# A change to a kernel

A Trainium2 kernel in Tile for eight cores. Each change is traced through the code before it is run; then its result is given, and at the end why.

## The inputs

From the reference program:

~~~python
D_MODEL = 2048
BATCH = 1
SEQ = 512
DEPTH = 1
CONV_WIDTH = D_MODEL // 2
CONV_K = 3
HEAD_DIM = 128
ATTN_WIDTH = D_MODEL // 2
N_HEADS = ATTN_WIDTH // HEAD_DIM
D_FF = 4 * D_MODEL
BLOCK_Q = 128
EPS = 1e-6
SPLIT_SIZES = (CONV_WIDTH, CONV_WIDTH, CONV_WIDTH,
               ATTN_WIDTH, ATTN_WIDTH, ATTN_WIDTH,
               N_HEADS, D_MODEL, D_MODEL)
IN_COLS = sum(SPLIT_SIZES)
SPLIT_POINTS = tuple(int(v) for v in np.cumsum(SPLIT_SIZES)[:-1])
kernel_name = "hybrid_conv_fox_gated_block"
_drawn_inputs = setup_float32
def setup_float32(seed: int = 0) -> dict:
    key = jax.random.key(0)
    ks = jax.random.split(key, 14)
    nrm = jax.random.normal
    x = nrm(ks[0], (BATCH, SEQ, D_MODEL), jnp.float32)
    g_mix = 1.0 + 0.02 * nrm(ks[1], (DEPTH, D_MODEL), jnp.float32)
    w_in = nrm(ks[2], (DEPTH, D_MODEL, IN_COLS), jnp.float32) * D_MODEL ** -0.5
    b_f = 2.0 + 0.5 * nrm(ks[3], (DEPTH, N_HEADS), jnp.float32)
    b_gate = 0.02 * nrm(ks[4], (DEPTH, 2 * D_MODEL), jnp.float32)
    conv_w = nrm(ks[5], (DEPTH, CONV_K, CONV_WIDTH), jnp.float32) * CONV_K ** -0.5
    w_conv_out = nrm(ks[6], (DEPTH, CONV_WIDTH, D_MODEL), jnp.float32) * CONV_WIDTH ** -0.5
    w_attn_out = nrm(ks[7], (DEPTH, ATTN_WIDTH, D_MODEL), jnp.float32) * ATTN_WIDTH ** -0.5
    w_mix_out = nrm(ks[8], (DEPTH, D_MODEL, D_MODEL), jnp.float32) * D_MODEL ** -0.5
    g_mlp = 1.0 + 0.02 * nrm(ks[9], (DEPTH, D_MODEL), jnp.float32)
    w_ff1 = nrm(ks[10], (DEPTH, D_MODEL, D_FF), jnp.float32) * D_MODEL ** -0.5
    w_ff2 = nrm(ks[11], (DEPTH, D_FF, D_MODEL), jnp.float32) * D_FF ** -0.5
    g_final = 1.0 + 0.02 * nrm(ks[12], (D_MODEL,), jnp.float32)
    return {"x": x, "g_mix": g_mix, "w_in": w_in, "b_f": b_f, "b_gate": b_gate,
            "conv_w": conv_w, "w_conv_out": w_conv_out, "w_attn_out": w_attn_out,
            "w_mix_out": w_mix_out, "g_mlp": g_mlp, "w_ff1": w_ff1, "w_ff2": w_ff2,
            "g_final": g_final}
def setup_float32(seed=0):
    import zlib
    import numpy as np
    out = dict(_drawn_inputs(seed))
    spreads = {}
    factors = {'g_mix': 2.867, 'b_gate': 8.0, 'g_mlp': 11.716, 'g_final': 8.474}
    for name, (base, spread) in spreads.items():
        noise = np.random.default_rng([zlib.crc32(name.encode()), seed]).standard_normal(out[name].shape)
        drawn = base * np.exp(spread * noise) if base else spread * noise
        out[name] = __import__('jax').numpy.asarray(drawn.astype(out[name].dtype))
    for name, factor in factors.items():
        out[name] = (out[name] * factor).astype(out[name].dtype)
    return out
def setup_inputs():
    return {k: jnp.asarray(v).astype(jnp.bfloat16) for k, v in setup_float32(0).items()}
~~~

## The kernel

This version passes the check below.

~~~python
from contextlib import ExitStack
import concourse.bass as bass
from concourse import mybir
BF = mybir.dt.bfloat16
F32 = mybir.dt.float32
ACT = mybir.ActivationFunctionType
ALU = mybir.AluOpType
ET = mybir.EngineType
AX = mybir.AxisListType
C8 = ("core_a", "core_b", "hbm")
GROUPS = [list(range(8))]
D, S, KT = 2048, 512, 16
EPS = 1e-6
RD = D ** -0.5
NEG = -1e30
NLE = "natural_log_exp_and_others"
SYNC = mybir.DependencyInfo(mybir.DependencyClass.Sync, mybir.DependencyReason.DATA)
def input_shard_spec():
    return {
        "x": (None, C8, None),
        "b_f": (None, C8),
        "conv_w": (None, None, C8),
        "w_conv_out": (None, None, C8),
        "w_attn_out": (None, None, C8),
        "w_mix_out": (None, None, C8),
        "g_mlp": (None, C8),
        "w_ff1": (None, None, C8),
    }
def kernel(tc, ins, outs):
    nc = tc.nc
    out = outs[0]
    x = ins["x"][0]
    w_in = ins["w_in"][0].rearrange("(k p) c -> p k c", p=128)
    with (
        tc.sbuf_pool(name="const", bufs=1) as cp,
        tc.sbuf_pool(name="wts", bufs=1) as wp,
        tc.sbuf_pool(name="act", bufs=1) as ap,
        tc.sbuf_pool(name="tmp", bufs=3) as tp,
        tc.psum_pool(name="mm", bufs=1) as mmp,
        tc.psum_pool(name="att", bufs=4) as atp,
        tc.manual_schedule(engines={ET.PE, ET.Activation, ET.DVE, ET.SP}),
    ):
        banks = [mmp.tile([128, 512], F32, name=f"bank{i}") for i in range(4)]
        turn = iter(range(10**6))
        def bank():
            return banks[next(turn) % 4]
        def after(dma, ins):
            tc.add_manual_dep(dma.ins, ins.ins.name, SYNC, reason="load paced by compute")
        head = ap.tile([128, 4, 1024], BF, name="head", tag="gm0")
        xs = head[:, 0]
        vrow = cp.tile([16, 128], BF, name="vrow")
        vrow2 = cp.tile([9, 128], BF, name="vrow2")
        for i in range(2):
            cols = slice(256 * i, 256 * i + 256)
            nc.sync.dma_start(out=xs.rearrange("p (j c) -> p j c", j=2)[:, :, cols],
                              in_=x.rearrange("t (h j c) -> (t h) j c", h=2, j=2)[:, :, cols])
            if i == 0:
                nc.sync.dma_start(out=vrow[:], in_=ins["g_mix"][0].rearrange("(k p) -> k p", p=128))
        apid = nc.scalar.partition_id()
        pid = nc.sync.partition_id()
        def load_in(name, off, width, n, step=KT):
            t = wp.tile([128, KT, width], BF, name=name, tag="w8" if n == 256 else "w4", bufs=2 if n == 256 else 6)
            for k in range(0, KT, step):
                loads.append(nc.sync.dma_start(out=t[:, k:k + step, 0:n], in_=w_in[:, k:k + step, bass.ds(pid * n + off, n)]))
            return t
        loads = []
        wgc = wp.tile([128, KT, 256], BF, name="wgc", tag="w8", bufs=2)
        def load_gc(eng, pid, q):
            return eng.dma_start(out=wgc[:].rearrange("p (j q) c -> p j q c", q=4)[:, :, q, :],
                                 in_=w_in.rearrange("p (j q) c -> p j q c", q=4)[:, :, q, bass.ds(pid * 256 + 6152, 256)])
        for q in range(2):
            load_gc(nc.scalar, apid, q)
        nc.scalar.preload_act_table_set(NLE)
        bf_c = cp.tile([128, 1], BF, name="bf_c")
        gfin = cp.tile([128, 256], BF, name="gfin")
        xw = ap.tile([128, 2 * D], BF, name="xw", tag="gm1")[0:64, 0:D]
        idb = cp.tile([128, 128], BF, name="idb")
        nc.gpsimd.memset(idb[:], 0.0)
        nc.gpsimd.affine_select(out=idb[:], in_=idb[:], compare_op=ALU.not_equal, fill=1.0, base=0,
                                pattern=[[-1, 128]], channel_multiplier=1)
        idf = cp.tile([128, 128], F32, name="idf")
        onef = cp.tile([128, 128], F32, name="onef")
        upf = cp.tile([128, 128], F32, name="upf")
        bones = cp.tile([128, 128], BF, name="bones")
        pairs = cp.tile([128, 128], F32, name="pairs")
        zb = cp.tile([128, 512], BF, name="zb")
        epsc = cp.tile([128, 1], F32, name="epsc")
        nc.vector.memset(zb[:], 0.0)
        red2 = cp.tile([128, 64], F32, name="red2")
        nc.vector.tensor_reduce(out=red2[:], in_=idb[:].rearrange("p (t h) -> p t h", h=2), axis=AX.X, op=ALU.add)
        nc.vector.tensor_copy(pairs[:].rearrange("p (t h) -> p t h", h=2),
                              red2[:].unsqueeze(2).to_broadcast([128, 64, 2]))
        nc.vector.memset(epsc[:], EPS)
        nc.gpsimd.tensor_copy(idf[:], idb[:])
        nc.gpsimd.memset(onef[:], 1.0)
        nc.gpsimd.affine_select(out=upf[:], in_=onef[:], compare_op=ALU.is_ge, fill=0.0, base=0,
                                pattern=[[1, 128]], channel_multiplier=-1)
        def open_group(dsts):
            group = ExitStack()
            cc = group.enter_context(tc.collective(replica_groups=GROUPS, shared_outs=dsts, sems=len(dsts)))
            return group, cc, iter(cc.sems)
        def gather(grp, dst, src, pattern="R p f -> S p R f", **kw):
            _, cc, sems = grp
            s = next(sems)
            inc = cc.remote_dma_broadcast_einops(dst, src, remote_sem=s, repeat=pattern, **kw)
            cc.wait_inc(s, inc, acquire=[dst])
        def alltoall(grp, dst, src, pattern, sizes):
            _, cc, sems = grp
            s = next(sems)
            inc = cc.remote_dma_broadcast_einops(dst, src, remote_sem=s, rearrange=pattern, sizes=sizes)
            cc.wait_inc(s, inc, acquire=[dst])
        hT = ap.tile([128, 8, 8, 2, 64], BF, name="hT", tag="hx")
        ORDER = [0, 4, 1, 5, 2, 6, 3, 7]
        r1b = ap.tile([128, S], F32, name="r1b")
        r1s = ap.tile([128, S], F32, name="r1s")
        xo = ap.tile([64, 8, 256], BF, name="xo")
        g0 = open_group([*(hT[:, i] for i in range(8)), r1b[:], xo[:]])
        def rstd(o, ms):
            t = tp.tile([128, 1], F32, name="lnv", tag="lnv")
            nc.scalar.activation(out=t[:], in_=ms, func=ACT.Ln, bias=epsc[:])
            nc.scalar.activation(out=o, in_=t[:], func=ACT.Exp, scale=-0.5)
        vecs = cp.tile([128, 16], F32, name="vecs")
        ss1 = cp.tile([128, 1], F32, name="ss1")
        r1 = cp.tile([128, 1], F32, name="r1")
        def keep_busy(n, w=512):
            warm = bank()
            for _ in range(n):
                nc.tensor.matmul(warm[:, 0:w], lhsT=zb[:, 0:128], rhs=zb[:, 0:w], start=True, stop=True)
        keep_busy(5)
        vps = atp.tile([128, 16], BF, name="vps", tag="att")
        nc.tensor.transpose(vps[:], vrow[:], idb[0:16, 0:16])
        nc.vector.tensor_copy(vecs[:], vps[:])
        nc.scalar.activation(out=head[:, 1], in_=xs, func=ACT.Square, scale=RD, accum_out=ss1[:])
        evac = []
        for i, c in enumerate(ORDER):
            ps = atp.tile([128, 128], BF, name="ps", tag="att")
            nc.tensor.transpose(ps[:], xs[:, c * 128:(c + 1) * 128], idb[:])
            own = head[:, 2, i * 128:(i + 1) * 128].rearrange("p (h t) -> p h t", h=2)
            evac.append(nc.vector.tensor_tensor(
                out=own, in0=ps[:].rearrange("p (t h) -> p h t", h=2),
                in1=vecs[:].rearrange("p (h c) -> p h c", h=2)[:, :, c:c + 1].to_broadcast([128, 2, 64]), op=ALU.mult))
            gather(g0, hT[:, i], own, "R p h t -> S p R h t")
            keep_busy(1, 128)
        rps = atp.tile([128, 1], F32, name="rps", tag="att")
        nc.tensor.matmul(rps[:], lhsT=pairs[:], rhs=ss1[:], start=True, stop=True)
        keep_busy(1)
        rstd(r1[:], rps[:])
        red = cp.tile([128, 16], F32, name="red")
        nc.vector.tensor_reduce(out=red[:], in_=idf[:].rearrange("p (c t) -> p t c", c=8), axis=AX.X, op=ALU.add)
        nc.vector.tensor_copy(bones[:].rearrange("p (c t) -> p c t", c=8),
                              red[:].unsqueeze(1).to_broadcast([128, 8, 16]))
        for q in (2, 3):
            after(load_gc(nc.sync, pid, q), evac[2])
        wq = load_in("wq", 3072, 128, 128, 4)
        after(loads[0], evac[7])
        for h in range(2):
            nc.sync.dma_start(
                out=vrow2[5 + 2 * h:7 + 2 * h, :],
                in_=ins["b_gate"][0][bass.ds(pid * 256 + h * D, 256)].rearrange("(m p) -> m p", p=128))
        nc.sync.dma_start(out=vrow2[0:2, :], in_=ins["g_mlp"][0].rearrange("(k p) -> k p", p=128))
        nc.sync.dma_start(out=vrow2[2:5, :], in_=ins["conv_w"][0])
        with nc.allow_non_contiguous_dma(reason="small"):
            nc.sync.dma_start(out=bf_c[:], in_=ins["b_f"][:, :].to_broadcast([128, 1]))
        wk = load_in("wk", 4096, 128, 128, 8)
        wv = load_in("wv", 5120, 130, 128)
        with nc.allow_non_contiguous_dma(reason="one column"):
            nc.sync.dma_start(out=wv[:, :, 128:129], in_=w_in[:, :, bass.ds(pid + 6144, 1)])
        crow = cp.tile([128, 128], BF, name="crow")
        selb = cp.tile([128, 4, 128], BF, name="selb")
        parts = cp.tile([128, 4], F32, name="parts")
        nc.vector.memset(crow[:], 0.0)
        nc.vector.tensor_reduce(out=parts[:], in_=idf[:, 0:96].rearrange("p (s t) -> p t s", s=3)[:, 0:4, :], axis=AX.X, op=ALU.add)
        nc.vector.tensor_copy(selb[:], parts[:].unsqueeze(2).to_broadcast([128, 4, 128]))
        bff = cp.tile([128, 1], F32, name="bff")
        vec2 = cp.tile([128, 9], F32, name="vec2")
        gmf, convf, bgf = vec2[:, 0:2], vec2[:, 2:5], vec2[:, 5:9]
        def proj(w, lo, t0=0, n=512, hook=(-1, None)):
            ps = bank()
            for k in range(KT):
                if k == hook[0]:
                    hook[1]()
                i, j = ORDER.index(k % 8), k // 8
                last = nc.tensor.matmul(ps[:, 0:n], lhsT=w[:, k, lo:lo + 128],
                                        rhs=hT[:, i, t0 // 64:(t0 + n) // 64, j, :], start=(k == 0), stop=(k == KT - 1))
            return ps, last
        gates = ap.tile([128, 4, S], F32, name="gates", tag="gu")
        def gate_out(ps, g, t0, n):
            t = tp.tile([128, S], F32, name="gt", tag="gt", bufs=2)
            nc.vector.tensor_tensor(out=t[:, 0:n], in0=ps[:, 0:n], in1=r1b[:, t0:t0 + n], op=ALU.mult)
            nc.scalar.activation(out=gates[:, g, t0:t0 + n], in_=t[:, 0:n], func=ACT.Sigmoid, bias=bgf[:, g:g + 1])
        hs = [ap.tile([128, 4, 2, S], BF, name=f"hs{i}", tag="t8", bufs=2) for i in range(2)]
        early = [bank() for m in range(2)]
        for i, c in enumerate(ORDER):
            for m in range(2):
                for j in range(2):
                    nc.tensor.matmul(early[m][:], lhsT=wgc[:, 8 * j + c, m * 128:(m + 1) * 128], rhs=hT[:, i, :, j, :],
                                     start=(i + j == 0), stop=(i + j == 8))
            nc.vector.tensor_copy(hs[i // 4][:, i % 4].rearrange("p j (r t) -> p r j t", r=8), hT[:, i])
        dgr = cp.tile([128, 64], F32, name="dgr")
        nc.vector.tensor_scalar(out=dgr[:], in0=idf[:].rearrange("p (t h) -> p t h", h=2)[:, :, 0], scalar1=r1[:],
                                scalar2=None, op0=ALU.mult)
        rown = cp.tile([128, 64], F32, name="rown")
        def send_r1():
            rrow = atp.tile([128, 64], F32, name="rrow", tag="att")
            nc.tensor.matmul(rrow[:], lhsT=onef[:], rhs=dgr[:], start=True, stop=True)
            sent = nc.scalar.copy(out=rown[:], in_=rrow[:])
            gather(g0, r1b[:].rearrange("p (r t) -> p r t", r=8), rown[:], "R p t -> S p R t")
            after(nc.sync.dma_start(out=xw, in_=x), sent)
            alltoall(g0, xo[:], xw, "R t (S f) -> S t R f", dict(S=8, R=8))
            g0[0].close()
        qT = ap.tile([128, S], BF, name="qT")
        kT = ap.tile([128, S], BF, name="kT")
        pq, _ = proj(wq, 0)
        v2 = atp.tile([128, 9], BF, name="v2", tag="att")
        nc.tensor.transpose(v2[:], vrow2[:], idb[0:9, 0:9])
        nc.vector.tensor_copy(vec2[:], v2[:])
        nc.vector.tensor_copy(bff[:], bf_c[:])
        pk, _ = proj(wk, 0, hook=(4, send_r1))
        wcc = load_in("wcc", 1024, 128, 128)
        ra = tp.tile([128, 256], F32, name="ra", tag="s1", bufs=5)
        nc.vector.tensor_scalar(out=ra[0:4, 0:128], in0=r1b[0:4, 0:128], scalar1=idf[0:4, 0:1], scalar2=None, op0=ALU.mult)
        for b in range(1, 4):
            nc.vector.scalar_tensor_tensor(out=ra[0:4, 0:128], in0=r1b[0:4, b * 128:(b + 1) * 128], scalar=idf[0:4, b:b + 1],
                                           in1=ra[0:4, 0:128], op0=ALU.mult, op1=ALU.add)
        for m in range(2):
            gate_out(early[m], m, 0, 512)
        nc.scalar.preload_act_table_set(NLE)
        r1c = cp.tile([128, 4], F32, name="r1c")
        v = ap.tile([128, 4, 128], BF, name="v")
        fl = cp.tile([128, 4], F32, name="fl")
        def values(b, ps):
            for i, c in enumerate(ORDER):
                for j in range(2):
                    nc.tensor.matmul(ps[:, 0:129], lhsT=hs[i // 4][:, i % 4, j, b * 128:(b + 1) * 128],
                                     rhs=wv[:, 8 * j + c, 0:129], start=(i + j == 0), stop=(i + j == 8))
        def values_out(b, ps):
            nc.vector.tensor_scalar(out=fl[:, b:b + 1], in0=ps[:, 128:129], scalar1=r1c[:, b:b + 1], scalar2=bff[:],
                                    op0=ALU.mult, op1=ALU.add)
            nc.vector.tensor_scalar(out=v[:, b, :], in0=ps[:, 0:128], scalar1=r1c[:, b:b + 1], scalar2=None, op0=ALU.mult)
        pv = [atp.tile([128, 512], F32, name="pv", tag="att") for b in range(2)] + [bank() for b in range(2)]
        values(0, pv[0])
        values(1, pv[1])
        rcp = atp.tile([128, 4], F32, name="rcp", tag="att")
        nc.tensor.matmul(rcp[:], lhsT=ra[0:4, 0:128], rhs=idf[0:4, 0:4], start=True, stop=True)
        sent = nc.vector.tensor_copy(r1c[:], rcp[:])
        wcv = load_in("wcv", 2048, 128, 128)
        after(loads[-1], sent)
        wcb = load_in("wcb", 0, 128, 128)
        wga = load_in("wga", 8200, 256, 256)
        wbr = wp.tile([128, 32, 256], BF, name="wbr", tag="wbr")
        wco, wao, wmx = wbr[:, 0:8], wbr[:, 8:16], wbr[:, 16:32]
        nc.sync.dma_start(out=wco, in_=ins["w_conv_out"][0].rearrange("(k p) c -> p k c", p=128))
        nc.sync.dma_start(out=wao, in_=ins["w_attn_out"][0].rearrange("(k p) c -> p k c", p=128))
        nc.sync.dma_start(out=wmx, in_=ins["w_mix_out"][0].rearrange("(k p) c -> p k c", p=128))
        gown = cp.tile([128, 256], BF, name="gown")
        nc.sync.dma_start(out=gown[:], in_=ins["g_final"][bass.ds(pid * 256, 256)].unsqueeze(0).to_broadcast([128, 256]))
        wf1 = [wp.tile([128, 16, 256], BF, name=f"wf1_{a}", tag="f1", bufs=4) for a in range(4)]
        wf1s = ins["w_ff1"][0].rearrange("(k p) (a c) -> p a k c", p=128, a=4)
        def load_f1(i):
            a, k = i // 2, i % 2 * 8
            return nc.sync.dma_start(out=wf1[a][:, k:k + 8, :], in_=wf1s[:, a, k:k + 8, :])
        for i in range(3):
            load_f1(i)
        values_out(0, pv[0])
        values_out(1, pv[1])
        nc.vector.tensor_tensor(out=qT[:], in0=pq[:], in1=r1b[:], op=ALU.mult)
        values(2, pv[2])
        values_out(2, pv[2])
        values(3, pv[3])
        values_out(3, pv[3])
        ga_all = [ap.tile([128, 8, 512], BF, name=f"ga_all{h}", tag=f"gm{h}") for h in range(2)]
        mg_all = [ap.tile([128, 2, 8, 256], BF, name=f"mg_all{h}", tag="t8", bufs=2) for h in range(2)]
        mg = [ap.tile([128, 512], BF, name=f"mg{h}") for h in range(2)]
        h2 = [ap.tile([128, 512], BF, name=f"h2{h}") for h in range(2)]
        x2t = ap.tile([128, 4, 256], BF, name="x2t")
        x2r = ap.tile([128, 4, 256], BF, name="x2r")
        g1 = open_group([ga_all[0][:], ga_all[1][:]])
        nabs = cp.tile([128, 4], F32, name="nabs")
        nc.vector.scalar_tensor_tensor(out=nabs[:], in0=fl[:], scalar=-1.0, in1=fl[:], op0=ALU.mult, op1=ALU.min)
        nc.vector.tensor_tensor(out=kT[:], in0=pk[:], in1=r1b[:], op=ALU.mult)
        ef = cp.tile([128, 4], F32, name="ef")
        nc.scalar.activation(out=ef[:], in_=nabs[:], func=ACT.Exp)
        lf = cp.tile([128, 4], F32, name="lf")
        nc.scalar.activation(out=lf[:], in_=ef[:], func=ACT.Ln, bias=1.0)
        logf = cp.tile([128, 4], F32, name="logf")
        nc.vector.scalar_tensor_tensor(out=logf[:], in0=fl[:], scalar=0.0, in1=lf[:], op0=ALU.min, op1=ALU.subtract)
        pref = cp.tile([128, 4], F32, name="pref")
        nc.vector.memset(pref[:, 0:1], 0.0)
        for j in range(1, 4):
            nc.vector.tensor_tensor(out=pref[:, j:j + 1], in0=pref[:, j - 1:j], in1=logf[:, j - 1:j], op=ALU.add)
        nc.vector.tensor_tensor(out=r1s[:], in0=r1b[:], in1=r1b[:], op=ALU.mult)
        ca = [ap.tile([128, 2, 256], BF, name=f"ca{h}") for h in range(2)]
        ncb = ap.tile([128, S], F32, name="ncb")
        scale = float(128) ** -0.5
        def scores(bs):
            mid = []
            for b in bs:
                w = 128 * (b + 1)
                sp = atp.tile([128, 512], F32, name="sp", tag="att")
                nc.tensor.matmul(sp[:, 0:w], lhsT=qT[:, b * 128:(b + 1) * 128], rhs=kT[:, 0:w], start=True, stop=True)
                lg = tp.tile([128, 512], F32, name="lg", tag="lg", bufs=2)
                if b:
                    nc.vector.scalar_tensor_tensor(out=lg[:, 0:w - 128], in0=sp[:, 0:w - 128], scalar=scale, in1=ncb[:, 0:w - 128],
                                                   op0=ALU.mult, op1=ALU.add)
                nc.vector.scalar_tensor_tensor(out=lg[:, w - 128:w], in0=sp[:, w - 128:w], scalar=scale, in1=ncm[:, b, :],
                                               op0=ALU.mult, op1=ALU.add)
                nmx = tp.tile([128, 1], F32, name="nmx", tag="nmx")
                nc.vector.tensor_reduce(out=nmx[:], in_=lg[:, 0:w], axis=AX.X, op=ALU.max, negate=True)
                pe = tp.tile([128, 512], F32, name="pe", tag="pe", bufs=2)
                sm = tp.tile([128, 1], F32, name="sm", tag="sm")
                nc.scalar.activation(out=pe[:, 0:w], in_=lg[:, 0:w], func=ACT.Exp, bias=nmx[:], accum_out=sm[:])
                mid.append((w, pe, sm))
            out = []
            for w, pe, sm in mid:
                rs = tp.tile([128, 1], F32, name="rs", tag="rs")
                nc.vector.reciprocal(out=rs[:], in_=sm[:])
                pb = tp.tile([128, 512], BF, name="pb", tag="pb", bufs=2)
                nc.vector.tensor_scalar(out=pb[:, 0:w], in0=pe[:, 0:w], scalar1=rs[:], scalar2=None, op0=ALU.mult)
                out.append(pb)
            return out
        def weigh_t(b, pb):
            pt = atp.tile([128, 4, 128], BF, name="pt", tag="att")
            for j in range(b + 1):
                nc.tensor.transpose(pt[:, j, :], pb[:, j * 128:(j + 1) * 128], idb[:])
            pts = tp.tile([128, 4, 128], BF, name="pts", tag="pts", bufs=2)
            nc.vector.tensor_copy(pts[:, 0:b + 1, :], pt[:, 0:b + 1, :])
            return pts
        def weigh_v(b, pts):
            op = atp.tile([128, 512], F32, name="op", tag="att")
            for j in range(b + 1):
                last = nc.tensor.matmul(op[:, 0:128], lhsT=v[:, j, :], rhs=pts[:, j, :], start=(j == 0), stop=(j == b))
            nc.scalar.copy(out=ca[b // 2][:, 1, (b % 2) * 128:(b % 2 + 1) * 128], in_=op[:, 0:128])
            return last
        def running_sum():
            cps = atp.tile([128, 512], F32, name="cps", tag="att")
            nc.tensor.matmul(cps[0:4, 0:128], lhsT=logf[:], rhs=upf[:], start=True, stop=False)
            nc.tensor.matmul(cps[0:4, 0:128], lhsT=pref[:], rhs=onef[:], start=False, stop=True)
            rest = tp.tile([128, 2, 128], F32, name="rest", tag="lg", bufs=2)
            midp = tp.tile([128, 128], BF, name="midp", tag="pb", bufs=2)
            nc.vector.tensor_scalar(out=crow[0:4], in0=cps[0:4, 0:128], scalar1=-1.0, scalar2=None, op0=ALU.mult)
            nc.vector.scalar_tensor_tensor(out=rest[0:4, 0, :], in0=cps[0:4, 0:128], scalar=-1.0, in1=crow[0:4],
                                           op0=ALU.mult, op1=ALU.subtract)
            nc.vector.tensor_copy(midp[0:4], rest[0:4, 0, :])
            nc.vector.tensor_tensor(out=crow[64:68], in0=rest[0:4, 0, :], in1=midp[0:4], op=ALU.subtract)
            nc.vector.tensor_copy(crow[32:36], midp[0:4])
        pcc, _ = proj(wcc, 0, hook=(8, running_sum))
        tcc = tp.tile([128, S], F32, name="tcc", tag="gt", bufs=2)
        bc = atp.tile([128, 512], F32, name="bc", tag="att")
        for j in range(4):
            nc.tensor.matmul(bc[:, j * 128:(j + 1) * 128], lhsT=selb[:, j, :], rhs=crow[:], start=True, stop=True)
        nc.vector.tensor_copy(ncb[:], bc[:])
        ncm = tp.tile([128, 4, 128], F32, name="ncm", tag="gt", bufs=2)
        for b in range(4):
            nc.gpsimd.affine_select(out=ncm[:, b, :], in_=ncb[:, b * 128:(b + 1) * 128], compare_op=ALU.is_ge, fill=NEG,
                                    base=0, pattern=[[-1, 128]], channel_multiplier=1)
        pb0, pb1 = scores((0, 1))
        nc.vector.tensor_tensor(out=tcc[:], in0=pcc[:], in1=r1s[:], op=ALU.mult)
        u = ap.tile([128, S + 2], F32, name="u")
        nc.vector.memset(u[:, 0:2], 0.0)
        y = ap.tile([128, S], F32, name="y")
        pcv, _ = proj(wcv, 0)
        p0 = weigh_t(0, pb0)
        p1 = weigh_t(1, pb1)
        pb2, pb3 = scores((2, 3))
        nc.vector.tensor_tensor(out=u[:, 2:S + 2], in0=pcv[:], in1=tcc[:], op=ALU.mult)
        nc.vector.tensor_scalar(out=y[:], in0=u[:, 0:S], scalar1=convf[:, 0:1], scalar2=None, op0=ALU.mult)
        for j in (1, 2):
            nc.vector.scalar_tensor_tensor(out=y[:], in0=u[:, j:S + j], scalar=convf[:, j:j + 1], in1=y[:],
                                           op0=ALU.mult, op1=ALU.add)
        nc.vector.tensor_tensor(out=y[:], in0=y[:], in1=r1b[:], op=ALU.mult)
        pcb, _ = proj(wcb, 0)
        weigh_v(0, p0)
        weigh_v(1, p1)
        p2 = weigh_t(2, pb2)
        p3 = weigh_t(3, pb3)
        for h in range(2):
            nc.vector.tensor_tensor(out=ca[h][:, 0, :], in0=pcb[:, h * 256:(h + 1) * 256],
                                    in1=y[:, h * 256:(h + 1) * 256], op=ALU.mult)
        gather(g1, ga_all[0][:], ca[0][:].rearrange("p a t -> p (a t)"))
        ga0, _ = proj(wga, 0)
        weigh_v(2, p2)
        lpv = weigh_v(3, p3)
        gather(g1, ga_all[1][:], ca[1][:].rearrange("p a t -> p (a t)"))
        gate_out(ga0, 2, 0, 512)
        ga1, _ = proj(wga, 128)
        gate_out(ga1, 3, 0, 512)
        nc.scalar.preload_act_table_set(NLE)
        after(load_f1(3), lpv)
        after(load_f1(4), lpv)
        g1[0].close()
        x2_t = ap.tile([128, 2, 2, 8, 256], BF, name="x2_t", tag="hx")
        g2 = open_group([mg_all[0][:, 0], mg_all[0][:, 1], mg_all[1][:, 0], mg_all[1][:, 1],
                         x2_t[:, 0, 0], x2_t[:, 0, 1], x2_t[:, 1, 0], x2_t[:, 1, 1], x2r[:]])
        for h in range(2):
            for m in range(2):
                br = []
                for a, w in ((0, wco), (1, wao)):
                    ps = bank()
                    for k in range(8):
                        last = nc.tensor.matmul(ps[:, 0:256], lhsT=w[:, k, m * 128:(m + 1) * 128],
                                                rhs=ga_all[h][:, k, a * 256:(a + 1) * 256], start=(k == 0), stop=(k == 7))
                    t = tp.tile([128, 256], F32, name="brt", tag="s1", bufs=5)
                    nc.vector.tensor_tensor(out=t[:], in0=ps[:, 0:256], in1=gates[:, 2 * a + m, h * 256:(h + 1) * 256],
                                            op=ALU.mult)
                    br.append(t)
                last = nc.vector.tensor_tensor(out=mg[h][:, m * 256:(m + 1) * 256], in0=br[0][:], in1=br[1][:], op=ALU.add)
                gather(g2, mg_all[h][:, m], mg[h][:, m * 256:(m + 1) * 256])
            after(load_f1(5 + h), last)
        xbs = []
        for h in range(2):
            pss = [bank() for m in range(2)]
            for m in range(2):
                for i in range(4):
                    nc.tensor.matmul(pss[m][:, i * 64:(i + 1) * 64], lhsT=xo[:, 4 * h + i, m * 128:(m + 1) * 128],
                                     rhs=idb[0:64, 0:64], start=(i == 0), stop=False)
            for m in range(2):
                ps = pss[m]
                for k in range(KT):
                    last = nc.tensor.matmul(ps[:, 0:256], lhsT=wmx[:, k % 8 * 2 + k // 8, m * 128:(m + 1) * 128],
                                            rhs=mg_all[h][:, k // 8, k % 8, :],
                                            start=False, stop=(k == KT - 1))
                fed = nc.vector.tensor_scalar(out=h2[h][:, m * 256:(m + 1) * 256], in0=ps[:, 0:256], scalar1=gmf[:, m:m + 1],
                                        scalar2=None, op0=ALU.mult)
                xb = tp.tile([128, 256], BF, name="xb", tag="xb", bufs=4)
                nc.scalar.copy(out=xb[:], in_=ps[:, 0:256])
                xbs.append((h, m, xb))
                gather(g2, x2_t[:, h, m], h2[h][:, m * 256:(m + 1) * 256])
            if h == 0:
                after(load_f1(7), fed)
        def residual_rows():
            for h, m, xb in xbs:
                pt = atp.tile([128, 2, 128], BF, name="x2p", tag="att")
                for i in range(2):
                    nc.tensor.transpose(pt[:, i, :], xb[:, i * 128:(i + 1) * 128], idb[:])
                nc.vector.tensor_copy(x2t[:, 2 * h:2 * h + 2, m * 128:(m + 1) * 128], pt[:])
            alltoall(g2, x2r[:], x2t[:], "R (S t) b f -> S (R t) b f", dict(S=8, R=8, t=16))
            g2[0].close()
        uT = ap.tile([128, 4, 8, 128], BF, name="uT", tag="gu")
        def up(f, h):
            ps = bank()
            for k in range(KT):
                nc.tensor.matmul(ps[:, 0:256], lhsT=wf1[f // 2][:, k % 8 * 2 + k // 8, (f % 2) * 128:(f % 2 + 1) * 128],
                                 rhs=x2_t[:, h, k // 8, k % 8, :],
                                 start=(k == 0), stop=(k == KT - 1))
            t = tp.tile([128, 2, 128], F32, name="rl", tag="s1", bufs=5)
            nc.scalar.activation(out=t[:].rearrange("p b t -> p (b t)"), in_=ps[:, 0:256], func=ACT.Relu)
            nc.vector.tensor_tensor(out=uT[:, 2 * h:2 * h + 2, f, :], in0=t[:], in1=t[:], op=ALU.mult)
        wf2s = ins["w_ff2"][0].rearrange("(k p) c -> p k c", p=128)
        wf2, wf2c = [], []
        for i in range(4):
            t = wp.tile([128, 1, D], BF, name=f"wf2_{i}", tag="w4", bufs=6)
            d = nc.sync.dma_start(out=t[:], in_=wf2s[:, bass.ds(pid * 8 + i, 1), :])
            if i == 0:
                after(d, fed)
            wf2.append(t[:, 0, :])
        for i in range(2):
            t = wp.tile([128, 2, D], BF, name=f"wf2_{4 + i}", tag="w8", bufs=2)
            nc.sync.dma_start(out=t[:], in_=wf2s[:, bass.ds(pid * 8 + 4 + 2 * i, 2), :])
            wf2 += [t[:, 0, :], t[:, 1, :]]
        for c in range(8):
            nc.sync.dma_start(out=gfin[16 * c:16 * c + 16, :],
                              in_=ins["g_final"][c * 256:(c + 1) * 256].unsqueeze(0).to_broadcast([16, 256]))
        def load_columns(a):
            t = wp.tile([128, 16, 256], BF, name=f"wf2c_{a}", tag="f1", bufs=4)
            for k in (0, 8):
                nc.sync.dma_start(out=t[:, k:k + 8, :], in_=wf2s[:, 16 * a + k:16 * a + k + 8, bass.ds(pid * 256, 256)])
            wf2c.append(t)
        ss = cp.tile([128, 4], F32, name="ss")
        r2 = cp.tile([128, 4], F32, name="r2")
        ssp = cp.tile([128, 1], F32, name="ssp")
        ssg = cp.tile([128, 8], F32, name="ssg")
        r2c = cp.tile([128, 1], F32, name="r2c")
        r2s = cp.tile([128, 1], F32, name="r2s")
        x2h = tp.tile([128, 256], BF, name="x2h", tag="xb", bufs=4)
        x2l = tp.tile([128, 256], BF, name="x2l", tag="xb", bufs=4)
        def inverse(o, ms):
            t = tp.tile([128, 4], F32, name="ms", tag="ms")[:, 0:o.shape[1]]
            nc.vector.tensor_scalar(out=t, in0=ms, scalar1=EPS, scalar2=None, op0=ALU.add)
            nc.vector.reciprocal(out=o, in_=t)
        def squares(o, i, scale=RD):
            sq = tp.tile([128, 256], F32, name="sq", tag="s1", bufs=5)
            nc.scalar.activation(out=sq[:, 0:i.shape[1]], in_=i, func=ACT.Square, scale=scale, accum_out=o)
        parts_of = {}
        def split(key, sums):
            part = tp.tile([128, 2, 4], BF, name="part", tag="part")[:, :, 0:sums.shape[1]]
            nc.vector.tensor_copy(part[:, 0], sums)
            nc.vector.tensor_tensor(out=part[:, 1], in0=sums, in1=part[:, 0], op=ALU.subtract)
            parts_of[key] = part
        def over_chunks(o, key):
            for i in range(2):
                nc.tensor.matmul(o, lhsT=bones[:], rhs=parts_of[key][:, i], start=(i == 0), stop=(i == 1))
        def mlp_scale():
            pss = atp.tile([128, 8], F32, name="pss", tag="att")
            over_chunks(pss[:, 0:4], "mlp")
            inverse(r2[:], pss[:, 0:4])
            sc = cp.tile([128, 1], F32, name="sc")
            nc.vector.tensor_reduce(out=sc[:], in_=ssg[:], axis=AX.X, op=ALU.add)
            inverse(r2c[:], sc[:])
            nc.vector.tensor_scalar(out=r2s[:], in0=r2c[:], scalar1=RD, scalar2=None, op0=ALU.mult)
            nc.vector.tensor_scalar(out=sc[:], in0=sc[:], scalar1=EPS, scalar2=None, op0=ALU.add)
            x2s = tp.tile([128, 256], F32, name="x2s", tag="s1", bufs=5)
            nc.vector.tensor_scalar(out=x2s[:], in0=x2t[:, 3, :], scalar1=sc[:], scalar2=None, op0=ALU.mult)
            nc.vector.tensor_copy(x2h[:], x2s[:])
            nc.vector.tensor_tensor(out=x2l[:], in0=x2s[:], in1=x2h[:], op=ALU.subtract)
        lo = [ap.tile([128, 2, D], BF, name=f"lo{h}", tag="t8", bufs=2) for h in range(2)]
        pr = [lo[h][:, 0].rearrange("p (r f) -> p r f", r=8) for h in range(2)]
        fall = [lo[h][:, 1] for h in range(2)]
        ut3 = wp.tile([128, 8, 8, 128], BF, name="ut3", tag="wbr")
        steps = [(f, h) for h in range(2) for f in range(4)] + [(f, h) for a in (2, 3) for h in range(2) for f in (2 * a, 2 * a + 1)]
        for i, (f, h) in enumerate(steps):
            if i == 1:
                residual_rows()
                g3 = open_group([ssg[:], ut3[:], pr[0], pr[1], fall[0]])
            up(f, h)
            if i == 4:
                squares(ssp[:], x2t[:, 3, :])
                gather(g3, ssg[:].unsqueeze(2), ssp[:], "R p f -> S p R f")
            if i == 7:
                for b in range(4):
                    squares(ss[:, b:b + 1], x2r[:, b, :])
            if i == 8:
                split("mlp", ss[:])
            if i == 10:
                mlp_scale()
            if i in (5, 7, 11, 15):
                load_columns(len(wf2c))
        gather(g3, ut3[:], uT[:, 3], "R p f t -> S p R f t")
        po = [ap.tile([128, 2, D], BF, name=f"po{h}", tag=f"gm{h}") for h in range(2)]
        hi = ap.tile([128, 4 * D], BF, name="hi", tag="hx")
        pr.append(hi[:, 0:D].rearrange("p (r f) -> p r f", r=8))
        fall.append(hi[:, D:2 * D])
        last_in = [hi[:, (4 + n) * 1024:(5 + n) * 1024].rearrange("p (r f) -> p r f", r=8) for n in range(2)]
        sg = cp.tile([128, 8, 2], F32, name="sg")
        last_out = po[1][:, 1]
        def down(b, grp, hooks={}):
            p = po[b // 2][:, b % 2]
            for c in range(4):
                if c in hooks:
                    hooks[c]()
                ps = bank()
                for f in range(8):
                    nc.tensor.matmul(ps[:], lhsT=uT[:, b, f, :], rhs=wf2[f][:, c * 512:(c + 1) * 512],
                                     start=(f == 0), stop=(f == 7))
                if c % 2:
                    nc.scalar.copy(out=p[:, c * 512:(c + 1) * 512], in_=ps[:])
                else:
                    nc.vector.tensor_copy(p[:, c * 512:(c + 1) * 512], ps[:])
            alltoall(grp, pr[b], p.rearrange("p (c f) -> p c f", c=8), "R (S t) c f -> S (c t) R f",
                     dict(S=8, R=8, t=16))
        y3s = {}
        def total(b):
            pa = tp.tile([128, 256], F32, name="pa", tag="s1", bufs=5)
            nc.vector.tensor_reduce(out=pa[:], in_=pr[b].rearrange("p r f -> p f r"), axis=AX.X, op=ALU.add)
            y3 = tp.tile([128, 256], F32, name="y3", tag="s1", bufs=5)
            nc.vector.scalar_tensor_tensor(out=y3[:], in0=pa[:], scalar=r2[:, b:b + 1], in1=x2r[:, b, :],
                                           op0=ALU.mult, op1=ALU.add)
            s3 = tp.tile([128, 1], F32, name="s3", tag="s3")
            squares(s3[:], y3[:])
            yg = tp.tile([128, 256], F32, name="yg", tag="yg", bufs=2)
            nc.vector.tensor_tensor(out=yg[:], in0=y3[:], in1=gfin[:], op=ALU.mult)
            split(b, s3[:])
            y3s[b] = yg
        def norm(b, grp):
            yg = y3s[b]
            pss3 = atp.tile([128, 8], F32, name="pss3", tag="att")
            over_chunks(pss3[:, 0:1], b)
            r3 = tp.tile([128, 1], F32, name="r3", tag="r3")
            rstd(r3[:], pss3[:, 0:1])
            fin = ap.tile([128, 256], BF, name=f"fin{b}")
            nc.vector.tensor_scalar(out=fin[:], in0=yg[:], scalar1=r3[:], scalar2=None, op0=ALU.mult)
            gather(grp, fall[b], fin[:], "R (c t) f -> S (R t) (c f)", sizes=dict(R=8, c=8, t=16))
            nc.sync.dma_start(out=out[0, b * 128:(b + 1) * 128, :], in_=fall[b])
        down(0, g3)
        down(1, g3, {2: lambda: total(0)})
        g3[0].close()
        g4 = open_group([pr[2], fall[1], fall[2], last_in[0], sg[:], last_in[1]])
        norm(0, g3)
        down(2, g4, {2: lambda: total(1)})
        mine = hi[:, 3 * D:3 * D + 256]
        s3p = cp.tile([128, 2], F32, name="s3p")
        hooks = {8: lambda: norm(1, g4), 24: lambda: total(2), 48: lambda: norm(2, g4)}
        for n in range(2):
            cols = slice(128 * n, 128 * n + 128)
            ps = bank()
            for i, part in enumerate((x2h, x2l)):
                nc.tensor.matmul(ps[:, 0:128], lhsT=idb[:], rhs=part[:, cols], start=(i == 0), stop=False)
            for k in range(64):
                if k % 2 == 0 and 32 * n + k // 2 in hooks:
                    hooks[32 * n + k // 2]()
                nc.tensor.matmul(ps[:, 0:128], lhsT=ut3[:, k // 8, k % 8, :], rhs=wf2c[k // 16][:, k % 16, cols],
                                 start=False, stop=(k == 63))
            squares(s3p[:, n:n + 1], ps[:, 0:128], r2s[:])
            if n:
                gather(g4, sg[:], s3p[:], "R p f -> S p R f")
            nc.vector.scalar_tensor_tensor(out=mine[:, cols], in0=ps[:, 0:128], scalar=r2c[:], in1=gown[:, cols],
                                           op0=ALU.mult, op1=ALU.mult)
            gather(g4, last_in[n], mine[:, cols], "R p f -> S p R f")
        s3 = tp.tile([128, 1], F32, name="s3", tag="s3")
        nc.vector.tensor_reduce(out=s3[:], in_=sg[:], axis=AX.XY, op=ALU.add)
        r3 = tp.tile([128, 1], F32, name="r3", tag="r3")
        rstd(r3[:], s3[:])
        def scaled(eng, n, c, d):
            o = last_out[:, c * 256:d * 256].rearrange("p (r f) -> p r f", f=256)[:, :, n * 128:(n + 1) * 128]
            if eng is nc.scalar:
                eng.mul(out=o, in_=last_in[n][:, c:d], mul=r3[:])
            else:
                eng.tensor_scalar(out=o, in0=last_in[n][:, c:d], scalar1=r3[:], scalar2=None, op0=ALU.mult)
        scaled(nc.vector, 0, 0, 2)
        scaled(nc.scalar, 0, 2, 8)
        for c, d, q in ((0, 2, nc.sync), (2, 6, nc.sync), (6, 8, nc.scalar)):
            scaled(nc.vector, 1, c, d)
            q.dma_start(out=out[0, 384:512, c * 256:d * 256], in_=last_out[:, c * 256:d * 256])
        g4[0].close()
~~~

## The check

Each version is built for the chip and then run in the instruction-level simulator with its race detector on. The run must end, and the outputs must be finite and agree with the reference within bounds. A version can fail by a data race, a semaphore race, a deadlock, NaN or inf, wrong values, a read of memory that it has not written, or a refusal by the build. The simulator fills memory that was never written with NaN and refuses most reads of bytes that still belong to an earlier tile. Tile gives a tile its slot at its first write; tiles of one tag take their slots in the order in which the code first writes them, while other ready work may be reordered; a deadlock over slots is found when the kernel is built.

## Change 1, to the kernel above

~~~diff
--- before.py
+++ after.py
@@ -149,10 +149,37 @@
         nc.vector.tensor_reduce(out=red[:], in_=idf[:].rearrange("p (c t) -> p t c", c=8), axis=AX.X, op=ALU.add)
         nc.vector.tensor_copy(bones[:].rearrange("p (c t) -> p c t", c=8),
                               red[:].unsqueeze(1).to_broadcast([128, 8, 16]))
-        for q in (2, 3):
-            after(load_gc(nc.sync, pid, q), evac[2])
+        after(load_gc(nc.sync, pid, 2), evac[2])
+        bff = cp.tile([128, 1], F32, name="bff")
+        vec2 = cp.tile([128, 9], F32, name="vec2")
+        gmf, convf, bgf = vec2[:, 0:2], vec2[:, 2:5], vec2[:, 5:9]
+        def proj(w, lo, t0=0, n=512, hook=(-1, None)):
+            ps = bank()
+            for k in range(KT):
+                if k == hook[0]:
+                    hook[1]()
+                i, j = ORDER.index(k % 8), k // 8
+                last = nc.tensor.matmul(ps[:, 0:n], lhsT=w[:, k, lo:lo + 128],
+                                        rhs=hT[:, i, t0 // 64:(t0 + n) // 64, j, :], start=(k == 0), stop=(k == KT - 1))
+            return ps, last
+        gates = ap.tile([128, 4, S], F32, name="gates", tag="gu")
+        def gate_out(ps, g, t0, n):
+            t = tp.tile([128, S], F32, name="gt", tag="gt", bufs=2)
+            scaled_in = nc.vector.tensor_tensor(out=t[:, 0:n], in0=ps[:, 0:n], in1=r1b[:, t0:t0 + n], op=ALU.mult)
+            nc.scalar.activation(out=gates[:, g, t0:t0 + n], in_=t[:, 0:n], func=ACT.Sigmoid, bias=bgf[:, g:g + 1])
+            return scaled_in
+        hs = [ap.tile([128, 4, 2, S], BF, name=f"hs{i}", tag="t8", bufs=2) for i in range(2)]
+        early = [bank() for m in range(2)]
+        hcopy = []
+        for i, c in enumerate(ORDER):
+            for m in range(2):
+                for j in range(2):
+                    nc.tensor.matmul(early[m][:], lhsT=wgc[:, 8 * j + c, m * 128:(m + 1) * 128], rhs=hT[:, i, :, j, :],
+                                     start=(i + j == 0), stop=(i + j == 8))
+            hcopy.append(nc.vector.tensor_copy(hs[i // 4][:, i % 4].rearrange("p j (r t) -> p r j t", r=8), hT[:, i]))
+        after(load_gc(nc.sync, pid, 3), hcopy[0])
         wq = load_in("wq", 3072, 128, 128, 4)
-        after(loads[0], evac[7])
+        after(loads[0], hcopy[3])
         for h in range(2):
             nc.sync.dma_start(
                 out=vrow2[5 + 2 * h:7 + 2 * h, :],
@@ -171,31 +198,6 @@
         nc.vector.memset(crow[:], 0.0)
         nc.vector.tensor_reduce(out=parts[:], in_=idf[:, 0:96].rearrange("p (s t) -> p t s", s=3)[:, 0:4, :], axis=AX.X, op=ALU.add)
         nc.vector.tensor_copy(selb[:], parts[:].unsqueeze(2).to_broadcast([128, 4, 128]))
-        bff = cp.tile([128, 1], F32, name="bff")
-        vec2 = cp.tile([128, 9], F32, name="vec2")
-        gmf, convf, bgf = vec2[:, 0:2], vec2[:, 2:5], vec2[:, 5:9]
-        def proj(w, lo, t0=0, n=512, hook=(-1, None)):
-            ps = bank()
-            for k in range(KT):
-                if k == hook[0]:
-                    hook[1]()
-                i, j = ORDER.index(k % 8), k // 8
-                last = nc.tensor.matmul(ps[:, 0:n], lhsT=w[:, k, lo:lo + 128],
-                                        rhs=hT[:, i, t0 // 64:(t0 + n) // 64, j, :], start=(k == 0), stop=(k == KT - 1))
-            return ps, last
-        gates = ap.tile([128, 4, S], F32, name="gates", tag="gu")
-        def gate_out(ps, g, t0, n):
-            t = tp.tile([128, S], F32, name="gt", tag="gt", bufs=2)
-            nc.vector.tensor_tensor(out=t[:, 0:n], in0=ps[:, 0:n], in1=r1b[:, t0:t0 + n], op=ALU.mult)
-            nc.scalar.activation(out=gates[:, g, t0:t0 + n], in_=t[:, 0:n], func=ACT.Sigmoid, bias=bgf[:, g:g + 1])
-        hs = [ap.tile([128, 4, 2, S], BF, name=f"hs{i}", tag="t8", bufs=2) for i in range(2)]
-        early = [bank() for m in range(2)]
-        for i, c in enumerate(ORDER):
-            for m in range(2):
-                for j in range(2):
-                    nc.tensor.matmul(early[m][:], lhsT=wgc[:, 8 * j + c, m * 128:(m + 1) * 128], rhs=hT[:, i, :, j, :],
-                                     start=(i + j == 0), stop=(i + j == 8))
-            nc.vector.tensor_copy(hs[i // 4][:, i % 4].rearrange("p j (r t) -> p r j t", r=8), hT[:, i])
         dgr = cp.tile([128, 64], F32, name="dgr")
         nc.vector.tensor_scalar(out=dgr[:], in0=idf[:].rearrange("p (t h) -> p t h", h=2)[:, :, 0], scalar1=r1[:],
                                 scalar2=None, op0=ALU.mult)
@@ -222,8 +224,7 @@
         for b in range(1, 4):
             nc.vector.scalar_tensor_tensor(out=ra[0:4, 0:128], in0=r1b[0:4, b * 128:(b + 1) * 128], scalar=idf[0:4, b:b + 1],
                                            in1=ra[0:4, 0:128], op0=ALU.mult, op1=ALU.add)
-        for m in range(2):
-            gate_out(early[m], m, 0, 512)
+        gated = [gate_out(early[m], m, 0, 512) for m in range(2)]
         nc.scalar.preload_act_table_set(NLE)
         r1c = cp.tile([128, 4], F32, name="r1c")
         v = ap.tile([128, 4, 128], BF, name="v")
@@ -242,9 +243,9 @@
         values(1, pv[1])
         rcp = atp.tile([128, 4], F32, name="rcp", tag="att")
         nc.tensor.matmul(rcp[:], lhsT=ra[0:4, 0:128], rhs=idf[0:4, 0:4], start=True, stop=True)
-        sent = nc.vector.tensor_copy(r1c[:], rcp[:])
+        nc.vector.tensor_copy(r1c[:], rcp[:])
         wcv = load_in("wcv", 2048, 128, 128)
-        after(loads[-1], sent)
+        after(loads[-1], gated[0])
         wcb = load_in("wcb", 0, 128, 128)
         wga = load_in("wga", 8200, 256, 256)
         wbr = wp.tile([128, 32, 256], BF, name="wbr", tag="wbr")
~~~

### Trace

**Step 1. The hunks in order.**
- Hunk 1: `load_gc(nc.sync, pid, 2)` stays ahead of the early gate block, paced by `evac[2]`. The definitions of `bff`, `vec2`, `proj`, `gates`, `gate_out`, `hs`, `early` and the 8-trip loop move up. `load_gc(nc.sync, pid, 3)` now stands after the loop, paced by `hcopy[0]`. The first `wq` load is paced by `hcopy[3]` instead of `evac[7]`. Touched: `wgc` (tag `w8`), `hT`, two `mm` banks, `hs` (tag `t8`), the SP queue.
- Hunk 2: the same block is removed from its old place, after the `selb` writes.
- Hunk 3: `gated` collects the DVE instructions returned by `gate_out`.
- Hunk 4: `wcv` is paced by `gated[0]` instead of the copy into `r1c`.

**Step 2. Which columns each `load_gc` writes.** The destination is `wgc[:].rearrange("p (j q) c -> p j q c", q=4)[:, :, q, :]`. KT is 16, so j runs over 0..3 and tile index k = 4j + q.
- q = 0 writes k = 0, 4, 8, 12.
- q = 1 writes k = 1, 5, 9, 13.
- q = 2 writes k = 2, 6, 10, 14.
- q = 3 writes k = 3, 7, 11, 15.

The q = 0 and 1 loads are issued by `load_gc(nc.scalar, apid, q)` near the top. The q = 2 load is issued on SP ahead of the moved block. These are disjoint pieces, so no load covers another's k.

**Step 3. Which columns the early loop reads.** The read is `lhsT=wgc[:, 8 * j + c, m * 128:(m + 1) * 128]` with `ORDER = [0, 4, 1, 5, 2, 6, 3, 7]`.
- Trip i = 0, c = 0 reads k = 0 and 8, from q = 0, already loaded in code order.
- Trip i = 1, c = 4 reads k = 4 and 12, also q = 0.
- Trip i = 4, c = 2 reads k = 2 and 10, q = 2. That load's line stands before the loop, so the read follows its write.
- Trip i = 6, c = 3 reads k = 3 and 11, q = 3.
- Trip i = 7, c = 7 reads k = 7 and 15, q = 3.

**Step 4. Question: is the q = 3 piece written before trips 6 and 7 read it?** The only writer is `after(load_gc(nc.sync, pid, 3), hcopy[0])`. In the new code this line stands after the whole `for i, c in enumerate(ORDER)` loop, because `hcopy` exists only there and the call is not placed inside the loop.

Dependencies are tracked from the instructions as they are traced. When the matmuls of trips 6 and 7 are traced, no write of k = 3, 7, 11 or 15 exists. They therefore get no wait on that load. When the load is traced, it overwrites bytes that an earlier instruction has read, so it gets a write-after-read wait on those matmuls.

The intended meaning, a load issued after the first copy and read by trip 6, is thus reversed. The pacing edge to `hcopy[0]` only adds a lower bound to the load's start; it gives the matmuls nothing to wait on.

**Step 5. Could the load still land first by timing?** `tc.manual_schedule` names PE and SP, and the trip-6 matmul precedes the load in code. The write-after-read edge holds the DMA until the trip-6 and trip-7 reads are done. No schedule therefore lets the load supply those trips.

**Step 6. What those bytes hold at trip 6.** `wgc` is the first tile of tag `w8` (`bufs=2`), and the other early `w8` tile is `wga`, loaded much later. Pool `wts` is new, and no other tile has used this slot. The tile has its slot already, from the q = 0 load, so there is no slot refusal. The bytes at k = 3, 7, 11 and 15 have simply never been written. In the simulator they are NaN. The first matmul to meet them is i = 6, m = 0, j = 0, at k = 3 for bank `early[0]`.

The outcome at this read is use of memory that was never written. Its NaN would go into `early[0]` and `early[1]`, then through `gate_out` into `gates[:, 0]` and `gates[:, 1]`, and on to the outputs.

**Step 7. Deadlock through the new pacing?** SP holds load q = 3 until `hcopy[0]` and the matmuls of trips 6 and 7. Those matmuls need `hT` from the gathers in `g0` and the loads of q = 0 to 2, all issued earlier. No edge runs back to SP's later queue entries. `wq` waits for `hcopy[3]`, which needs only `hT[:, 3]`. `proj(wq, 0)` comes after the early loop on PE, so PE reaches its wait after every PE instruction that `wq` needs has been issued. No cycle forms.

**Step 8. Banks and accumulation.** `bank()` calls keep their order: the last `keep_busy(1)` precedes `early` in both versions, and no `bank()` call lies between the block's new and old places. `early` takes two different banks. Each is opened by one `start` at i + j = 0 and closed at i + j = 8, which is i = 7, j = 1. Each group owns its bank, so the Trainium skill's PSUM rule, that a group's first matmul clears the bits over its whole bank on the quadrants it writes, is not violated.

**Step 9. The moved DVE work.** The `hs` copies now precede `memset(crow)`, `parts` and `selb` on DVE. `selb` is first read by the `bc` matmuls, and `crow` is first rewritten and read in `running_sum`; both are later. `vec2` is only sliced at its new place, and its write `nc.vector.tensor_copy(vec2[:], v2[:])` still precedes the sigmoid that reads `bgf`. These close.

**Step 10. `gated[0]` as the pace of `wcv`.** `gate_out` returns the DVE `tensor_tensor`, and `gated` is built before `load_in("wcv", ...)`. That instruction needs `early[0]` and `r1b`, and `r1b` comes from `send_r1`, which hooks into `proj(wk, 0)`. The `xw` load inside it is traced before `wcc` on SP, and `wk` is already queued. `wcv` is the fifth of six `w4` tiles, so no slot wait is involved. Dropping the `sent` name loses nothing, as `r1c` is still written by the same copy before `values_out`.

**Step 11. Weighing.** One fault is certain on every schedule: the matmuls of trips 6 and 7 read the q = 3 quarter of `wgc` before its only load, which is itself made to wait for them. No race arises, since the write-after-read edge orders the pair, only the wrong way round. The nearest rival is the NaN that follows downstream, but the unwritten read is met first. The forecast is a failure as a read of never-written memory, at the early matmul with c = 3.

Verdict before the run: it reads memory that it has not written, or goes out of bounds (chance of passing: 3 in 100).

### Result

The version read memory that it had not written, or went out of bounds.

~~~text
concourse.bass_interp.WorkerFailure: Worker process crashed during simulation: 1 (exit code 1), 2 (exit code 1), 3 (exit code 1), 4 (exit code 1), 5 (exit code 1), 6 (exit code 1), 7 (exit code 1), 8 (exit code 1)
Worker 1 raised RuntimeError: Attempt to read data for sbuf tensor wgc_128 (id: 9) accessed memory that's uninitialized
(The other workers' errors are in this exception's `raised`, and on stderr.)
~~~

## Trying a fix

Steps 4 and 6 found it: `wgc_128`, reported uninitialized, is the tile whose k = 3, 7, 11 and 15 the early matmuls read before `load_gc(nc.sync, pid, 3)` is traced. The repair traces that load after `hcopy[0]` exists and before trip 6, so it moves into the loop.

~~~diff
--- before.py
+++ after.py
@@ -178,5 +178,6 @@
                                      start=(i + j == 0), stop=(i + j == 8))
             hcopy.append(nc.vector.tensor_copy(hs[i // 4][:, i % 4].rearrange("p j (r t) -> p r j t", r=8), hT[:, i]))
-        after(load_gc(nc.sync, pid, 3), hcopy[0])
+            if i == 0:
+                after(load_gc(nc.sync, pid, 3), hcopy[0])
         wq = load_in("wq", 3072, 128, 128, 4)
         after(loads[0], hcopy[3])
~~~

The load is traced at the end of trip 0, so the matmuls of trips 6 and 7 wait for its write. It waits for `hcopy[0]`, which needs `hT[:, 0]` and earlier DVE work but no early matmul, so no cycle forms. The SP order, tile first writes, slots and bank turns are unchanged. The remaining risk is a fault in the `hcopy[3]` or `gated[0]` pacing that the crash hid; both sources depend only on loads already queued on SP. Chance of passing: 93 in 100.

The patched version passed the check.

The pass confirms that the q = 3 load is traced early enough; the patched version was not run on a chip. The patch cures the fault and gives up no part of the change, though no run tested the `hcopy[3]` or `gated[0]` pacing alone. "both sources depend only on loads already queued on SP" is false: they also need gathered `hT`, `gated[0]` needs gathered `r1b`, and half of its `wgc` is loaded through `nc.scalar`.

## Why change 1 failed

The rule that decides the case is Tile's: dependencies follow code order, so in straight code a read waits for a write of the same bytes only if that write is traced before it. The two runs agree with it.

The unchanged kernel was protected because both `load_gc` calls on SP, q = 2 and 3, stood before the early loop.

A chip would be harmed: the matmuls of trips 6 and 7 would multiply whatever the SBUF bytes held, giving wrong gates.

The trace in hindsight. Step 4 decided it, with steps 2 and 3 giving the right indices and step 5 closing the escape by timing.

Step 10 is false in "the fifth of six `w4` tiles". `w4` has six buffers but ten tiles: `wq`, `wk`, `wv`, `wcc`, `wcv`, `wcb` and the four `wf2_0` to `wf2_3`. `wcv` is fifth, so its conclusion of no slot wait stands.

Step 4 gives a false reason in "`hcopy` exists only there": `hcopy[0]` exists from trip 0 on, as the patched version shows. That the load's line stands after the loop is true, and the conclusion rests on that alone.

Step 7 is false in "needs only `hT[:, 3]`": that copy also follows the copies of trips 0 to 2 on the in-order DVE queue.

The pass of the patched version settles, for the simulator, the doubts of steps 7 to 10 about `hcopy[3]`, banks, moved DVE work and `gated[0]`, taken together, since those lines are unchanged there. It does not test step 7's wait of the q = 3 load for trips 6 and 7, which the patch removes.

To carry over. When a load is moved so that its pacing can name an instruction inside a loop, list which loop trips read the loaded slice and check that the load's line precedes the first of them. A pacing edge delays the load but gives its readers no wait.
